# A change to a kernel

A Trainium2 kernel in Tile. Each change is traced through the code before it is run; then its result is given, and at the end why.

## The inputs

From the reference program:

~~~python
D_MODEL = 1024
BATCH = 1
SEQ = 256
DEPTH = 1
ATTN_HEADS = 8
HEAD_DIM = D_MODEL // 16
ATTN_WIDTH = ATTN_HEADS * HEAD_DIM
ROPE_DIM = HEAD_DIM // 4
ROPE_THETA = 500000.0
MOBA_BLOCK = 256
MOBA_TOP_K = 3
QUERY_CHUNK = 64
POOL_WINDOWS = (2, 4, 8, 16)
POOL_GROUPS = len(POOL_WINDOWS)
POOL_WIDTH = D_MODEL // 2
POOL_GROUP_DIM = POOL_WIDTH // POOL_GROUPS
N_BRANCHES = 2
IN_WIDTH = 3 * ATTN_WIDTH + POOL_WIDTH + N_BRANCHES * D_MODEL
D_FF = 2816
CONV_WIDTH = 3
EPS = 1e-6
NEG_INF = -1e30
kernel_name = "hybrid_moba_pool_convffn"
_drawn_inputs = setup_inputs
def setup_inputs(seed: int = 0) -> dict:
    key = jax.random.key(seed)
    ks = jax.random.split(key, 17)
    L = DEPTH
    f32 = jnp.float32
    def nrm(k, shape, scale):
        return jax.random.normal(k, shape, f32) * scale
    return {
        "x": nrm(ks[0], (BATCH, SEQ, D_MODEL), 1.0),
        "norm_mix_g": 1.0 + nrm(ks[1], (L, D_MODEL), 0.02),
        "w_in": nrm(ks[2], (L, D_MODEL, IN_WIDTH), D_MODEL ** -0.5),
        "b_gate": nrm(ks[3], (L, N_BRANCHES * D_MODEL), 0.1),
        "q_norm_g": 1.0 + nrm(ks[4], (L, HEAD_DIM), 0.02),
        "k_norm_g": 1.0 + nrm(ks[5], (L, HEAD_DIM), 0.02),
        "w_pool": nrm(ks[6], (L, POOL_GROUPS, POOL_GROUP_DIM, POOL_GROUP_DIM), POOL_GROUP_DIM ** -0.5),
        "pool_scale": 1.0 + nrm(ks[7], (L, POOL_WIDTH), 0.1),
        "w_branch_attn": nrm(ks[8], (L, ATTN_WIDTH, D_MODEL), ATTN_WIDTH ** -0.5),
        "w_branch_pool": nrm(ks[9], (L, POOL_WIDTH, D_MODEL), POOL_WIDTH ** -0.5),
        "w_out": nrm(ks[10], (L, D_MODEL, D_MODEL), D_MODEL ** -0.5),
        "norm_ffn_g": 1.0 + nrm(ks[11], (L, D_MODEL), 0.02),
        "w_up": nrm(ks[12], (L, D_MODEL, 2 * D_FF), D_MODEL ** -0.5),
        "conv_w": nrm(ks[13], (L, CONV_WIDTH, 2 * D_FF), CONV_WIDTH ** -0.5),
        "conv_b": nrm(ks[14], (L, 2 * D_FF), 0.02),
        "w_down": nrm(ks[15], (L, D_FF, D_MODEL), D_FF ** -0.5),
    }
def setup_inputs(seed=0):
    import zlib
    import numpy as np
    out = dict(_drawn_inputs(seed))
    spreads = {}
    factors = {'norm_mix_g': 4.839,
     'b_gate': 3.091,
     'q_norm_g': 8.0,
     'k_norm_g': 8.0,
     'norm_ffn_g': 4.003,
     'conv_b': 4.211}
    for name, (base, spread) in spreads.items():
        noise = np.random.default_rng([zlib.crc32(name.encode()), seed]).standard_normal(out[name].shape)
        drawn = base * np.exp(spread * noise) if base else spread * noise
        out[name] = __import__('jax').numpy.asarray(drawn.astype(out[name].dtype))
    for name, factor in factors.items():
        out[name] = (out[name] * factor).astype(out[name].dtype)
    return out
~~~

## The kernel

This version passes the check below.

~~~python
from contextlib import ExitStack
import concourse.bass as bass
import concourse.tile as tile
from concourse import mybir
from concourse.masks import make_identity
from concourse._compat import with_exitstack
F32 = mybir.dt.float32
F32R = mybir.dt.float32r
AF = mybir.ActivationFunctionType
ALU = mybir.AluOpType
AX = mybir.AxisListType
P = 128
S = 256
NT = S // P
D = 1024
KD = D // P
H = 8
DH = 64
AW = H * DH
KA = AW // P
PW = 512
NG = 4
WINDOWS = (2, 4, 8, 16)
FF = 2816
KF = FF // P
ROPE = 16
HALF = ROPE // 2
EPS = 1e-6
NEG = -1e30
CH = 2048
C_FFN = 0
C_BG = C_FFN + KD
C_PS = C_BG + 2 * KD
C_CW = C_PS + NG
C_CB = C_CW + 3 * 2 * KF
C_QG = C_CB + 2 * KF
C_KG = C_QG + DH
C_COS = C_KG + DH
C_SIN = C_COS + NT * ROPE
C_END = C_SIN + NT * ROPE
LAG = 3
WARM = 10
AHEAD = 5
@with_exitstack
def hybrid_layer_kernel(ctx: ExitStack, tc: tile.TileContext, xT_d, gmix_d, par_d, wqkv_d, wpg_d,
                        wpool_d, wba_d, wbp_d, wout_d, wup_d, wdn_d, out_d):
    nc = tc.nc
    const = ctx.enter_context(tc.tile_pool(name="const", bufs=1))
    raw_p = ctx.enter_context(tc.tile_pool(name="raw", bufs=4))
    whi_p = ctx.enter_context(tc.tile_pool(name="whi", bufs=4))
    wlo_p = ctx.enter_context(tc.tile_pool(name="wlo", bufs=4))
    act = ctx.enter_context(tc.tile_pool(name="act", bufs=1))
    mm = ctx.enter_context(tc.tile_pool(name="mm", bufs=4, space=bass.MemoryType.PSUM))
    ps2 = ctx.enter_context(tc.tile_pool(name="ps2", bufs=2, space=bass.MemoryType.PSUM))
    mixer = ExitStack()
    tmp = mixer.enter_context(tc.tile_pool(name="tmp", bufs=2))
    def bank(name):
        return mm.tile([P, 512], F32, tag="mm", name=name)
    def high(hi, src, scale=1.0):
        nc.scalar.activation(hi, src, AF.Copy, scale=scale)
    def low(lo, hi, src, scale=None):
        if scale is None:
            nc.vector.tensor_tensor(lo, src, hi.bitcast(F32), ALU.subtract)
        else:
            nc.vector.scalar_tensor_tensor(lo, src, scale, hi.bitcast(F32), ALU.mult, ALU.subtract)
    def mm3(out, st, mv, start, stop, **kw):
        (sh, sl), (mh, ml) = st, mv
        nc.tensor.matmul(out, sh, mh, start=start, stop=False, **kw)
        nc.tensor.matmul(out, sh, ml, start=False, stop=False, **kw)
        nc.tensor.matmul(out, sl, mh, start=False, stop=stop, **kw)
    order = [("q", wqkv_d[c]) for c in range(2)] + [("k", wqkv_d[2 + c]) for c in range(2)]
    order += [("v", wqkv_d[4 + c]) for c in range(2)] + [("p", wpg_d[c]) for c in range(2)]
    order += [("g", wpg_d[2 + c]) for c in range(6)] + [("pool", wpool_d)]
    order += [("g", wpg_d[2 + c]) for c in range(6, KD)]
    order += [("bp", wbp_d[c]) for c in range(2)] + [("ba", wba_d[c]) for c in range(2)]
    order += [("o", wout_d[c]) for c in range(4)]
    for i in range(KF):
        order.append(("up", wup_d[i]))
        if i >= LAG and (i - LAG) % 2 == 0:
            order.append(("dn", wdn_d[(i - LAG) // 2]))
    order += [("dn", wdn_d[c]) for c in range((KF - LAG + 1) // 2, KF // 2)]
    raws, his, los = {}, {}, {}
    loaded = [0]
    def load(parts=1, between=None):
        c = loaded[0]
        if c == len(order):
            return
        loaded[0] += 1
        name, src = order[c]
        n = src.shape[-1]
        raws[c] = raw_p.tile([P, CH], F32, tag="raw", name=f"raw_{name}{c}")
        cuts = [i * n // parts for i in range(parts + 1)] if isinstance(parts, int) else parts
        for i in range(len(cuts) - 1):
            if between:
                between(i)
            nc.sync.dma_start(out=raws[c][:, cuts[i]:cuts[i + 1]], in_=src[:, cuts[i]:cuts[i + 1]])
    pieces = []
    for c, (name, src) in enumerate(order):
        n, parts = src.shape[-1], 4 if name == "q" else 2 if src.shape[-1] == CH else 1
        pieces += [(c, slice(i * n // parts, (i + 1) * n // parts), i == 0, i == parts - 1) for i in range(parts)]
    at = [0, 0]
    def next_high():
        if at[0] < len(pieces):
            c, sl, first, _ = pieces[at[0]]
            at[0] += 1
            if first:
                his[c] = whi_p.tile([P, CH], F32R, tag="whi", name=f"hi_{order[c][0]}{c}")
                los[c] = wlo_p.tile([P, CH], F32R, tag="wlo", name=f"lo_{order[c][0]}{c}")
            high(his[c][:, sl], raws[c][:, sl])
    def next_low():
        if at[1] < at[0]:
            c, sl, _, last = pieces[at[1]]
            at[1] += 1
            low(los[c][:, sl], his[c][:, sl], raws[c][:, sl])
            if last:
                load()
    used = [0]
    def ahead(upto=0):
        next_high()
        next_low()
        if at[1] - sum(p[0] < used[0] for p in pieces) < upto:
            next_high()
            next_low()
    def chunk(name):
        c = used[0]
        used[0] += 1
        assert order[c][0] == name and all(p[0] > c for p in pieces[at[1]:]), (name, order[c][0])
        print("lead", name, c, [p[0] for p in pieces[:at[1]]].count(c+1), at[1]-len([p for p in pieces if p[0]<c]))
        return his[c], los[c]
    ones = const.tile([P, P], F32, name="ones")
    nc.vector.memset(ones, 1.0)
    gmix = const.tile([P, KD], F32, name="gmix")
    nc.scalar.dma_start(out=gmix, in_=gmix_d)
    xT = act.tile([P, KD, S], F32, name="xT")
    xhi = act.tile([P, KD, S], F32R, tag="xhi", name="xhi")
    xlo = act.tile([P, KD, S], F32R, tag="xlo", name="xlo")
    par = const.tile([P, C_END], F32, name="par")
    scrap = const.tile([P, 1], F32, name="scrap")
    nc.scalar.activation(scrap, ones[:, 0:1], AF.Copy)
    XC = ([0, 512, 1024, 2048], [0, 1024, 2048])
    for c in range(2):
        def with_x(i):
            sl = slice(4 * c + XC[c][i] // 512, 4 * c + XC[c][i + 1] // 512)
            nc.sync.dma_start(out=xT[:, sl, :], in_=xT_d[:, sl, :])
        load(XC[c], with_x)
    load(2)
    nc.sync.dma_start(out=par, in_=par_d)
    load()
    warm = bank("ps_warm")
    for i in range(WARM):
        nc.tensor.matmul(warm[:, 0:P], ones, ones, start=True, stop=True)
    ident = const.tile([P, P], F32, name="ident")
    make_identity(nc, ident)
    mhalf = const.tile([P, H], F32, name="mhalf")
    nc.gpsimd.memset(mhalf, -0.5)
    mask = const.tile([P, 3, P], F32, name="mask")
    nc.gpsimd.memset(mask, 0.0)
    nc.gpsimd.affine_select(out=mask[:, 1:3, :], in_=mask[:, 1:3, :], compare_op=ALU.is_ge, fill=NEG,
                            base=0, pattern=[[0, 2], [-1, P]], channel_multiplier=1)
    rcnt = const.tile([P, 16], F32, name="rcnt")
    nc.gpsimd.iota(rcnt, pattern=[[1, 16]], base=1, channel_multiplier=0,
                   allow_small_or_imprecise_dtypes=True)
    ssum = tmp.tile([P, S], F32, tag="ssum", bufs=1, name="ssum")
    for k in range(KD):
        if k == 0:
            nc.vector.tensor_scalar(xhi[:, k, :], xT[:, k, :], gmix[:, k:k + 1], None, op0=ALU.mult)
        else:
            high(xhi[:, k, :], xT[:, k, :], gmix[:, k:k + 1])
        low(xlo[:, k, :], xhi[:, k, :], xT[:, k, :], gmix[:, k:k + 1])
        ahead()
        if k == 0:
            nc.gpsimd.tensor_tensor(ssum, xT[:, 0, :], xT[:, 0, :], ALU.mult)
        else:
            s1 = tmp.tile([P, S], F32, tag="pl", name=f"s1_{k}")
            nc.gpsimd.tensor_tensor(s1, xT[:, k, :], xT[:, k, :], ALU.mult)
            nc.gpsimd.tensor_tensor(ssum, ssum, s1, ALU.add)
    nc.vector.reciprocal(rcnt, rcnt)
    R1 = const.tile([P, S], F32, name="R1")
    rtok1 = const.tile([P, NT], F32, name="rtok1")
    R2 = const.tile([P, S], F32, name="R2")
    rtok2 = const.tile([P, NT], F32, name="rtok2")
    diag = const.tile([P, NT, P], F32, name="diag")
    def token_rms(pr, ss, rtok, name):
        for t in range(NT):
            nc.tensor.matmul(pr[:, t:t + 1], ss[:, t * P:(t + 1) * P], ones[:, 0:1], start=True, stop=True)
        v = const.tile([P, NT], F32, name=f"var_{name}")
        nc.vector.tensor_scalar(v, pr[:, 0:NT], 1.0 / D, EPS, op0=ALU.mult, op1=ALU.add)
        nc.gpsimd.tensor_tensor(rtok, v, mhalf[:, 0:NT], ALU.pow)
    def diagonal(rtok):
        for t in range(NT):
            nc.vector.tensor_scalar(diag[:, t, :], ident, rtok[:, t:t + 1], None, op0=ALU.mult)
    def spread_rms(pb, R):
        nc.tensor.matmul(pb, ones, diag.rearrange("p t c -> p (t c)"), start=True, stop=True)
        nc.vector.tensor_copy(R, pb)
    qkT = act.tile([P, 2, KA, S], F32, tag="qk", name="qkT")
    qT, kT = qkT[:, 0], qkT[:, 1]
    vn = act.tile([P, 2 * NT, AW], F32, tag="v", name="vn")
    def project(name, hook):
        pt = [bank(f"ps_{name}{t}") for t in range(NT)]
        for k in range(KD):
            if k % 4 == 0:
                hi, lo = chunk(name)
            sl = slice((k % 4) * 512, (k % 4 + 1) * 512)
            for sx, wx in ((xhi, hi), (xlo, hi), (xhi, lo)):
                for t in range(NT):
                    nc.tensor.matmul(pt[t], sx[:, k, t * P:(t + 1) * P], wx[:, sl], start=k == 0 and sx is xhi and wx is hi,
                                     stop=k == KD - 1 and wx is lo)
            hook(k)
        return pt
    def norm_evacuate(pt, t, gcol, name):
        r = rtok1[:, t:t + 1]
        g = par[:, None, gcol:gcol + DH].to_broadcast([P, H, DH])
        p3 = pt.rearrange("p (h d) -> p h d", d=DH)
        qg = tmp.tile([P, 2, 3 * P], F32, tag="big", bufs=4, name=f"qg_{name}{t}")
        qg = qg.rearrange("p a b -> p (a b)")[:, 0:AW].rearrange("p (h d) -> p h d", d=DH)
        q2 = tmp.tile([P, H, DH], F32, tag="q2", bufs=1, name=f"q2_{name}{t}")
        nc.scalar.activation(q2, p3, AF.Square, scale=r)
        nc.vector.scalar_tensor_tensor(qg, p3, r, g, ALU.mult, ALU.mult)
        ss = tmp.tile([P, H], F32, tag="ss", name=f"ss_{name}{t}")
        nc.vector.tensor_reduce(ss, q2, axis=AX.X, op=ALU.add)
        nc.vector.tensor_scalar(ss, ss, 1.0 / DH, EPS, op0=ALU.mult, op1=ALU.add)
        rh = tmp.tile([P, H], F32, tag="rh", name=f"rh_{name}{t}")
        nc.gpsimd.tensor_tensor(rh, ss, mhalf[:, 0:H], ALU.pow)
        nc.gpsimd.tensor_tensor(qg, qg, rh[:, :, None].to_broadcast([P, H, DH]), ALU.mult)
        cos = par[:, None, C_COS + t * ROPE:C_COS + (t + 1) * ROPE].to_broadcast([P, H, ROPE])
        sin = par[:, None, C_SIN + t * ROPE:C_SIN + (t + 1) * ROPE]
        ta = tmp.tile([P, H, ROPE], F32, tag="ropea", name=f"ra_{name}{t}")
        tb = tmp.tile([P, H, ROPE], F32, tag="ropeb", name=f"rb_{name}{t}")
        nc.gpsimd.tensor_tensor(ta, qg[:, :, 0:ROPE], cos, ALU.mult)
        nc.gpsimd.tensor_tensor(tb[:, :, 0:HALF], qg[:, :, HALF:ROPE],
                                sin[:, :, 0:HALF].to_broadcast([P, H, HALF]), ALU.mult)
        nc.gpsimd.tensor_tensor(tb[:, :, HALF:ROPE], qg[:, :, 0:HALF],
                                sin[:, :, HALF:ROPE].to_broadcast([P, H, HALF]), ALU.mult)
        nc.gpsimd.tensor_tensor(qg[:, :, 0:ROPE], ta, tb, ALU.add)
        return qg
    def to_heads(qg, t, dst, name):
        pq = bank(f"ps_t{name}{t}")
        flat = qg.rearrange("p h d -> p (h d)")
        for j in range(KA):
            nc.tensor.transpose(pq[:, j * P:(j + 1) * P], flat[:, j * P:(j + 1) * P], ident)
        nc.scalar.activation(dst[:, :, t * P:(t + 1) * P], pq.rearrange("p (j c) -> p j c", c=P), AF.Copy)
    def on_q(k):
        if k % 2 == 1:
            next_high()
            if k > 1:
                next_low()
    def on_k(k):
        if k == 0:
            stat.append(ps2.tile([P, 2, 512], F32, tag="ps2", name="ps_n1"))
            token_rms(stat[0][:, 0, :], ssum, rtok1, "n1")
        if k % 2 == 1:
            ahead()
        if k == 1:
            diagonal(rtok1)
            qg.append(norm_evacuate(ptq[0], 0, C_QG, "q"))
        if k == 3:
            qg.append(norm_evacuate(ptq[1], 1, C_QG, "q"))
        if k == 5:
            spread_rms(stat[0][:, 1, 0:S], R1)
    def on_v(k):
        if k % 2 == 1:
            ahead()
        if k == 1:
            kg.append(norm_evacuate(ptk[0], 0, C_KG, "k"))
        if k == 3:
            kg.append(norm_evacuate(ptk[1], 1, C_KG, "k"))
    qg, kg, stat = [], [], []
    ptq = project("q", on_q)
    ptk = project("k", on_k)
    ptv = project("v", on_v)
    for t in range(NT):
        nc.scalar.activation(vn[:, t, :], ptv[t], AF.Copy, scale=rtok1[:, t:t + 1])
    for t in range(NT):
        to_heads(qg[t], t, qT, "q")
    due = {}
    clock = [0]
    def later(n, fn, *args):
        due.setdefault(clock[0] + n, []).append((fn, args))
    def tick():
        clock[0] += 1
        for fn, args in due.pop(clock[0], []):
            fn(*args)
    def feature_tile(w, c, name):
        hi, lo = w
        ps = bank(f"ps_{name}")
        for k in range(KD):
            sl = slice(k * 256 + c * P, k * 256 + (c + 1) * P)
            mm3(ps[:, 0:S], (hi[:, sl], lo[:, sl]), (xhi[:, k, :], xlo[:, k, :]), k == 0, k == KD - 1)
        return ps
    poolh = act.tile([P, NG, S], F32R, tag="poolh", name="poolh")
    pooll = act.tile([P, NG, S], F32R, tag="pooll", name="pooll")
    PAD = 16
    def pool_group(g, ps):
        w = WINDOWS[g]
        u = tmp.tile([P, PAD + S], F32, tag="pu", name=f"pu{g}")
        nc.gpsimd.memset(u[:, 0:PAD], 0.0)
        nc.vector.tensor_tensor(u[:, PAD:], ps[:, 0:S], R1, ALU.mult)
        cur, step = u, 1
        while step < w:
            nxt = tmp.tile([P, PAD + S], F32, tag=f"pw{step % 3}", bufs=2, name=f"pw{g}_{step}")
            nc.gpsimd.tensor_copy(nxt[:, 0:step], cur[:, 0:step])
            nc.gpsimd.tensor_tensor(nxt[:, step:], cur[:, step:], cur[:, 0:PAD + S - step], ALU.add)
            cur, step = nxt, 2 * step
        later(2, pool_mean, g, u, cur)
    def pool_mean(g, u, cur):
        w = WINDOWS[g]
        pl = tmp.tile([P, S], F32, tag="pl", name=f"pl{g}")
        nc.vector.scalar_tensor_tensor(pl, cur[:, PAD:], 1.0 / w, u[:, PAD:], ALU.mult, ALU.subtract)
        fix = tmp.tile([P, 16], F32, tag="fix", name=f"fix{g}")
        nc.vector.tensor_tensor(fix[:, 0:w - 1], cur[:, PAD:PAD + w - 1], rcnt[:, 0:w - 1], ALU.mult)
        nc.vector.tensor_tensor(pl[:, 0:w - 1], fix[:, 0:w - 1], u[:, PAD:PAD + w - 1], ALU.subtract)
        high(poolh[:, g, :], pl)
        later(1, low, pooll[:, g, :], poolh[:, g, :], pl)
    for b in range(2):
        w = chunk("p")
        for c in range(2):
            ps = feature_tile(w, c, f"u{b}{c}")
            tick()
            ahead()
            pool_group(2 * b + c, ps)
        if b == 0:
            for t in range(NT):
                to_heads(kg[t], t, kT, "k")
    ath = act.tile([P, KA, S], F32R, tag="ath", name="ath")
    atl = act.tile([P, KA, S], F32R, tag="atl", name="atl")
    gates = act.tile([P, 2 * KD, S], F32, name="gates")
    def scores(hp):
        ps = ps2.tile([P, 2, 512], F32, tag="ps2", name=f"ps_s{hp}")
        for j in range(2):
            rows = slice(j * DH, (j + 1) * DH)
            nc.tensor.matmul(ps[:, j, 0:S], qT[rows, hp, P:S], kT[rows, hp, :], start=True, stop=True)
            nc.tensor.matmul(ps[:, j, S:S + P], qT[rows, hp, 0:P], kT[rows, hp, 0:P], start=True, stop=True)
        sm = tmp.tile([P, 2, 3 * P], F32, tag="big", bufs=4, name=f"sm{hp}")
        nc.vector.tensor_tensor(sm, ps[:, :, 0:3 * P],
                                mask.rearrange("p a b -> p (a b)")[:, None, :].to_broadcast([P, 2, 3 * P]), ALU.add)
        mx = tmp.tile([P, 2, 2], F32, tag="mx", name=f"mx{hp}")
        nc.vector.tensor_reduce(mx[:, 1, :], sm[:, :, 0:S], axis=AX.X, op=ALU.max)
        nc.vector.tensor_reduce(mx[:, 0, :], sm[:, :, S:3 * P], axis=AX.X, op=ALU.max)
        nc.vector.tensor_scalar(mx, mx, -(DH ** -0.5), None, op0=ALU.mult)
        sums = tmp.tile([P, 2, 2], F32, tag="sums", name=f"sums{hp}")
        for j in range(2):
            for t, cols in ((1, slice(0, S)), (0, slice(S, 3 * P))):
                nc.scalar.activation(sm[:, j, cols], sm[:, j, cols], AF.Exp, bias=mx[:, t, j:j + 1],
                                     scale=DH ** -0.5, accum_out=sums[:, t, j:j + 1])
        later(3, weigh, hp, sm, sums)
    def weigh(hp, sm, sums):
        pp = ps2.tile([P, 2, 512], F32, tag="ps2", name=f"ps_p{hp}")
        for j in range(2):
            for b in range(3):
                nc.tensor.transpose(pp[:, j, b * P:(b + 1) * P], sm[:, j, b * P:(b + 1) * P], ident)
        rs = tmp.tile([P, 2, 2], F32, tag="rs", name=f"rs{hp}")
        nc.vector.reciprocal(rs, sums)
        pT = tmp.tile([P, 2, 3 * P], F32, tag="big", bufs=4, name=f"pT{hp}")
        nc.scalar.activation(pT, pp[:, :, 0:3 * P], AF.Copy)
        later(1, values, hp, pT, rs)
    def values(hp, pT, rs):
        po = bank(f"ps_o{hp}")
        pov = po[:, 0:2 * P].rearrange("p (t j d) -> p t j d", t=2, j=2)
        for j in range(2):
            h = 2 * hp + j
            cs = slice(h * DH, (h + 1) * DH)
            nc.tensor.matmul(pov[:, 0, j, :], pT[:, j, S:3 * P], vn[:, 0, cs], start=True, stop=True)
            nc.tensor.matmul(pov[:, 1, j, :], pT[:, j, 0:P], vn[:, 0, cs], start=True, stop=False)
            nc.tensor.matmul(pov[:, 1, j, :], pT[:, j, P:S], vn[:, 1, cs], start=False, stop=True)
        an = tmp.tile([P, 2, 2, DH], F32, tag="an", name=f"an{hp}")
        nc.vector.tensor_tensor(an, pov, rs[:, :, :, None].to_broadcast([P, 2, 2, DH]), ALU.mult)
        later(1, heads_out, hp, an)
    def heads_out(hp, an):
        pa = bank(f"ps_a{hp}")
        for t in range(NT):
            nc.tensor.transpose(pa[:, t * P:(t + 1) * P], an[:, t].rearrange("p j d -> p (j d)"), ident)
        high(ath[:, hp, :], pa[:, 0:S])
        low(atl[:, hp, :], ath[:, hp, :], pa[:, 0:S])
    def sigmoids(*fs):
        for f in fs:
            nc.scalar.activation(gates[:, f, :], gates[:, f, :], AF.Sigmoid, bias=par[:, C_BG + f:C_BG + f + 1])
    def pool_maps():
        wph, wpl = chunk("pool")
        for i in range(2):
            pm = bank(f"ps_m{i}")
            for g in (2 * i, 2 * i + 1):
                sl = slice(g * P, (g + 1) * P)
                mm3(pm[:, (g % 2) * S:(g % 2 + 1) * S], (wph[:, sl], wpl[:, sl]),
                    (poolh[:, g, :], pooll[:, g, :]), True, True)
            later(1 + i, pool_scaled, i, pm)
    def pool_scaled(i, pm):
        for g in (2 * i, 2 * i + 1):
            o = pm[:, (g % 2) * S:(g % 2 + 1) * S]
            high(poolh[:, g, :], o, par[:, C_PS + g:C_PS + g + 1])
        for g in (2 * i, 2 * i + 1):
            o = pm[:, (g % 2) * S:(g % 2 + 1) * S]
            low(pooll[:, g, :], poolh[:, g, :], o, par[:, C_PS + g:C_PS + g + 1])
    for n in range(2 * KD):
        if n % 4 == 0:
            scores(n // 4)
        if n == 12:
            pool_maps()
            ahead()
        b, c = n // 2, n % 2
        if c == 0:
            w = chunk("g")
        ps = feature_tile(w, c, f"g{n}")
        tick()
        ahead(AHEAD if n % 2 else 0)
        nc.vector.tensor_tensor(gates[:, n, :], ps[:, 0:S], R1, ALU.mult)
        if n == 2 * KD - 2:
            sigmoids(*range(KD, n + 1))
    sigmoids(2 * KD - 1)
    def branch(src, oph, opl, j, w):
        hi, lo = w
        ps = bank(f"ps_b{src}{j}")
        for k in range(4):
            sl = slice(k * 512 + (j % 4) * P, k * 512 + (j % 4 + 1) * P)
            mm3(ps[:, 0:S], (hi[:, sl], lo[:, sl]), (oph[:, k, :], opl[:, k, :]), k == 0, k == 3)
        return ps
    for j in range(KD):
        if j % 4 == 0:
            w = chunk("bp")
        ps = branch("p", poolh, pooll, j, w)
        if j % 2 == 1:
            tick()
            ahead()
        if j in (4, 6):
            ahead()
        sigmoids(j)
        nc.vector.tensor_tensor(gates[:, KD + j, :], ps[:, 0:S], gates[:, KD + j, :], ALU.mult)
    mixer.close()
    tmp = ctx.enter_context(tc.tile_pool(name="ffn", bufs=2))
    mh = act.tile([P, KD, S], F32R, tag="qk", name="mh")
    ml = act.tile([P, KD, S], F32R, tag="v", name="ml")
    pend = []
    for j in range(KD):
        if j % 4 == 0:
            w = chunk("ba")
        ps = branch("a", ath, atl, j, w)
        if j in (1, 3):
            ahead()
        nc.vector.tensor_tensor(gates[:, j, :], ps[:, 0:S], gates[:, j, :], ALU.mult)
        nc.gpsimd.tensor_tensor(gates[:, j, :], gates[:, j, :], gates[:, KD + j, :], ALU.add)
        high(mh[:, j, :], gates[:, j, :])
        if j:
            low(ml[:, j - 1, :], mh[:, j - 1, :], gates[:, j - 1, :])
    low(ml[:, KD - 1, :], mh[:, KD - 1, :], gates[:, KD - 1, :])
    hhi = act.tile([P, KD, S], F32R, tag="xhi", name="hhi")
    hlo = act.tile([P, KD, S], F32R, tag="xlo", name="hlo")
    ss2 = tmp.tile([P, S], F32, tag="ss2", bufs=1, name="ss2")
    def tile_part(w, opers, c, ps, ks):
        hi, lo = w
        oph, opl = opers
        for k in ks:
            sl = slice(k * 256 + c * P, k * 256 + (c + 1) * P)
            mm3(ps[:, 0:S], (hi[:, sl], lo[:, sl]), (oph[:, k, :], opl[:, k, :]), k == 0, k == KD - 1)
    def residual(j, ps):
        nc.vector.tensor_tensor(xT[:, j, :], ps[:, 0:S], xT[:, j, :], ALU.add)
        high(hhi[:, j, :], xT[:, j, :], par[:, C_FFN + j:C_FFN + j + 1])
        s2 = tmp.tile([P, S], F32, tag="s2", name=f"s2_{j}")
        nc.scalar.activation(s2, xT[:, j, :], AF.Square)
        if j == 0:
            nc.gpsimd.tensor_copy(ss2, s2)
        else:
            nc.gpsimd.tensor_tensor(ss2, ss2, s2, ALU.add)
        low(hlo[:, j, :], hhi[:, j, :], xT[:, j, :], par[:, C_FFN + j:C_FFN + j + 1])
    for b in range(4):
        w = chunk("o")
        ps = [bank(f"ps_out{b}{c}") for c in range(2)]
        if b == 0:
            for ks in (range(KD - 1), range(KD - 1, KD)):
                for c in range(2):
                    tile_part(w, (mh, ml), c, ps[c], ks)
            ahead()
            residual(0, ps[0])
            ahead()
            residual(1, ps[1])
        else:
            for c in range(2):
                tile_part(w, (mh, ml), c, ps[c], range(KD))
                ahead()
                residual(2 * b + c, ps[c])
    acch, accl = {}, {}
    def taps(u, f, c):
        cw = [par[:, C_CW + j * 2 * KF + f:C_CW + j * 2 * KF + f + 1] for j in range(3)]
        nc.vector.scalar_tensor_tensor(c[:, 1:S], u[:, 0:S - 1], cw[1], c[:, 1:S], ALU.mult, ALU.add)
        nc.vector.scalar_tensor_tensor(c[:, 2:S], u[:, 0:S - 2], cw[0], c[:, 2:S], ALU.mult, ALU.add)
    def normed(ps, f, name):
        u = tmp.tile([P, S], F32, tag="u", bufs=4, name=f"u_{name}")
        nc.vector.tensor_tensor(u, ps[:, 0:S], R2, ALU.mult)
        c = tmp.tile([P, S], F32, tag="cv", bufs=5, name=f"c_{name}")
        cw = par[:, C_CW + 2 * 2 * KF + f:C_CW + 2 * 2 * KF + f + 1]
        nc.scalar.activation(c, u, AF.Identity, scale=cw, bias=par[:, C_CB + f:C_CB + f + 1])
        return u, c
    def gate_done(i, uc):
        taps(uc[0], i, uc[1])
        nc.scalar.activation(uc[1], uc[1], AF.Silu)
    def value_done(i, g, uc):
        taps(uc[0], KF + i, uc[1])
        nc.vector.tensor_tensor(uc[1], g[1], uc[1], ALU.mult)
        acch[i] = tmp.tile([P, S], F32R, tag="ah", bufs=LAG + 2, name=f"ah{i}")
        accl[i] = tmp.tile([P, S], F32R, tag="al", bufs=LAG + 2, name=f"al{i}")
        high(acch[i], uc[1])
        return uc[1]
    acc = []
    wd = {}
    def down(i, ms):
        if i % 2 == 0 and i // 2 not in wd:
            wd[i // 2] = chunk("dn")
        hi, lo = wd[i // 2]
        for m in ms:
            sl = slice((i % 2) * D + m * P, (i % 2) * D + (m + 1) * P)
            o = acc[m // 4][:, (m // 2) % 2, (m % 2) * S:(m % 2 + 1) * S]
            first = i == 0 and m % 2 == 0
            nc.tensor.matmul(o, hi[:, sl], acch[i], start=first, stop=False, skip_group_check=True)
            nc.tensor.matmul(o, hi[:, sl], accl[i], start=False, stop=False, skip_group_check=True)
            nc.tensor.matmul(o, lo[:, sl], acch[i], start=False, stop=i == KF - 1, skip_group_check=True)
    def finish(i, act_i):
        low(accl[i], acch[i], act_i)
    def up_tile(w, c, i):
        ps = bank(f"ps_up{i}_{c}")
        tile_part(w, (hhi, hlo), c, ps, range(KD))
        return ps
    w0 = chunk("up")
    ps0 = [bank(f"ps_up0_{c}") for c in range(2)]
    for ks in (range(KD - 1), range(KD - 1, KD)):
        for c in range(2):
            tile_part(w0, (hhi, hlo), c, ps0[c], ks)
    stat = ps2.tile([P, 2, 512], F32, tag="ps2", name="ps_n2")
    token_rms(stat[:, 0, :], ss2, rtok2, "n2")
    ahead()
    w = chunk("up")
    ps = [bank("ps_up1_0")]
    tile_part(w, (hhi, hlo), 0, ps[0], range(4))
    diagonal(rtok2)
    spread_rms(stat[:, 1, 0:S], R2)
    tile_part(w, (hhi, hlo), 0, ps[0], range(4, KD))
    ug = normed(ps0[0], 0, "g0")
    uv = normed(ps0[1], KF, "v0")
    gate_done(0, ug)
    done = value_done(0, ug, uv)
    for i in range(1, KF):
        if i > 1:
            w = chunk("up")
            ps = [up_tile(w, 0, i)]
        ug = normed(ps[0], i, f"g{i}")
        if i > 1:
            ahead()
        finish(i - 1, done)
        ps.append(up_tile(w, 1, i))
        uv = normed(ps[1], KF + i, f"v{i}")
        gate_done(i, ug)
        ahead()
        if i >= LAG:
            if i == LAG:
                acc += [ps2.tile([P, 2, 512], F32, tag="ps2", name=f"ps_d{n}") for n in range(2)]
            down(i - LAG, range(KD))
            ahead(AHEAD)
        done = value_done(i, ug, uv)
    finish(KF - 1, done)
    for i in range(KF - LAG, KF - 2):
        down(i, range(KD))
        ahead()
        ahead()
    for b in (0, 2, 1, 3):
        for i in (KF - 2, KF - 1):
            down(i, (2 * b, 2 * b + 1))
        o = tmp.tile([P, 2, S], F32, tag="o", bufs=2, name=f"o{b}")
        nc.vector.tensor_tensor(o, acc[b // 2][:, b % 2, :].rearrange("p (a s) -> p a s", a=2),
                                xT[:, 2 * b:2 * b + 2, :], ALU.add)
        nc.sync.dma_start(out=out_d[:, 2 * b:2 * b + 2, :], in_=o)
    last = {}
    for i in nc.cur_bb.bb.instructions:
        if i.engine in last:
            tc.add_manual_dep(i, last[i.engine].name,
                              mybir.DependencyInfo(mybir.DependencyClass.NoSync, mybir.DependencyReason.DATA),
                              reason="program order")
        last[i.engine] = i
def _tiles(np, w, cols):
    k, n = w.shape
    return w.reshape(k // P, P, n // cols, cols).transpose(2, 1, 0, 3)
def _layout(np, x, norm_mix_g, w_in, b_gate, q_norm_g, k_norm_g, w_pool, pool_scale, w_branch_attn,
            w_branch_pool, w_out, norm_ffn_g, w_up, conv_w, conv_b, w_down):
    def cols(v):
        return v.reshape(-1, P).T
    def every(v):
        return np.broadcast_to(v.reshape(1, -1), (P, v.size))
    w_in = w_in[0]
    wqkv = _tiles(np, w_in[:, :3 * AW], 512).reshape(3, P, 2, CH).transpose(0, 2, 1, 3).reshape(6, P, CH)
    wpg = _tiles(np, w_in[:, 3 * AW:], 256).reshape(-1, P, CH)
    up = w_up[0].reshape(D, 2, KF, P).transpose(0, 2, 1, 3).reshape(D, 2 * FF)
    f = np.float32
    inv = np.power(f(500000.0), -(np.arange(HALF, dtype=f) / f(HALF))).astype(f)
    ang = np.arange(S, dtype=f)[:, None] * inv[None, :]
    cos, sin = np.cos(ang).astype(f), np.sin(ang).astype(f)
    cc = np.concatenate([cos, cos], 1).reshape(NT, P, ROPE).transpose(1, 0, 2).reshape(P, -1)
    ss = np.concatenate([-sin, sin], 1).reshape(NT, P, ROPE).transpose(1, 0, 2).reshape(P, -1)
    par = np.concatenate([cols(norm_ffn_g[0]), cols(b_gate[0]), cols(pool_scale[0]),
                          cols(conv_w[0]), cols(conv_b[0]),
                          every(q_norm_g[0]), every(k_norm_g[0]), cc, ss], axis=1)
    return {
        "xT": x[0].T.reshape(KD, P, S).transpose(1, 0, 2),
        "gmix": cols(norm_mix_g[0]),
        "par": par,
        "wqkv": wqkv,
        "wpg": wpg,
        "wpool": w_pool[0].transpose(1, 0, 2).reshape(P, NG * P),
        "wba": _tiles(np, w_branch_attn[0], 512).reshape(2, P, CH),
        "wbp": _tiles(np, w_branch_pool[0], 512).reshape(2, P, CH),
        "wout": _tiles(np, w_out[0], 256).reshape(4, P, CH),
        "wup": _tiles(np, up, 256).reshape(KF, P, CH),
        "wdn": w_down[0].reshape(KF // 2, 2, P, D).transpose(0, 2, 1, 3).reshape(KF // 2, P, CH),
    }
def kernel(**inputs):
    import numpy as np
    import concourse.bacc as bacc
    from concourse.bass_utils import run_bass_kernel_spmd
    nc = bacc.Bacc("TRN2", target_bir_lowering=False, num_devices=1)
    arrays, args = {}, []
    for name, a in _layout(np, **{k: np.asarray(v) for k, v in inputs.items()}).items():
        a = np.ascontiguousarray(a)
        arrays[f"in_{name}"] = a
        args.append(nc.dram_tensor(f"in_{name}", a.shape, mybir.dt.from_np(a.dtype), kind="ExternalInput").ap())
    args.append(nc.dram_tensor("out_T", (P, KD, S), F32, kind="ExternalOutput").ap())
    with tile.TileContext(nc) as tc:
        hybrid_layer_kernel(tc, *args)
    r = run_bass_kernel_spmd(nc, [arrays], core_ids=[0])
    got = r.results[0]["out_T"]
    return np.ascontiguousarray(got.transpose(2, 1, 0).reshape(1, S, D))
~~~

## The check

Each version is built for the chip and then run in the instruction-level simulator with its race detector on. The run must end, and the outputs must be finite and agree with the reference within bounds. A version can fail by a data race, a semaphore race, a deadlock, NaN or inf, wrong values, a read of memory that it has not written, or a refusal by the build. The simulator fills memory that was never written with NaN and refuses most reads of bytes that still belong to an earlier tile. Tile gives a tile its slot at its first write; tiles of one tag take their slots in the order in which the code first writes them, while other ready work may be reordered; a deadlock over slots is found when the kernel is built.

## Change 1, to the kernel above

~~~diff
--- before.py
+++ after.py
@@ -41,14 +41,16 @@
 LAG = 3
 WARM = 10
 AHEAD = 5
+WBUFS = 4
+RAWBUFS = 4
 @with_exitstack
 def hybrid_layer_kernel(ctx: ExitStack, tc: tile.TileContext, xT_d, gmix_d, par_d, wqkv_d, wpg_d,
                         wpool_d, wba_d, wbp_d, wout_d, wup_d, wdn_d, out_d):
     nc = tc.nc
     const = ctx.enter_context(tc.tile_pool(name="const", bufs=1))
-    raw_p = ctx.enter_context(tc.tile_pool(name="raw", bufs=4))
-    whi_p = ctx.enter_context(tc.tile_pool(name="whi", bufs=4))
-    wlo_p = ctx.enter_context(tc.tile_pool(name="wlo", bufs=4))
+    raw_p = ctx.enter_context(tc.tile_pool(name="raw", bufs=RAWBUFS))
+    whi_p = ctx.enter_context(tc.tile_pool(name="whi", bufs=WBUFS))
+    wlo_p = ctx.enter_context(tc.tile_pool(name="wlo", bufs=WBUFS))
     act = ctx.enter_context(tc.tile_pool(name="act", bufs=1))
     mm = ctx.enter_context(tc.tile_pool(name="mm", bufs=4, space=bass.MemoryType.PSUM))
     ps2 = ctx.enter_context(tc.tile_pool(name="ps2", bufs=2, space=bass.MemoryType.PSUM))
@@ -70,8 +72,8 @@
         nc.tensor.matmul(out, sl, mh, start=False, stop=stop, **kw)
     order = [("q", wqkv_d[c]) for c in range(2)] + [("k", wqkv_d[2 + c]) for c in range(2)]
     order += [("v", wqkv_d[4 + c]) for c in range(2)] + [("p", wpg_d[c]) for c in range(2)]
-    order += [("g", wpg_d[2 + c]) for c in range(6)] + [("pool", wpool_d)]
-    order += [("g", wpg_d[2 + c]) for c in range(6, KD)]
+    order += [("g", wpg_d[2 + c]) for c in range(5)] + [("pool", wpool_d)]
+    order += [("g", wpg_d[2 + c]) for c in range(5, KD)]
     order += [("bp", wbp_d[c]) for c in range(2)] + [("ba", wba_d[c]) for c in range(2)]
     order += [("o", wout_d[c]) for c in range(4)]
     for i in range(KF):
@@ -99,16 +101,21 @@
         n, parts = src.shape[-1], 4 if name == "q" else 2 if src.shape[-1] == CH else 1
         pieces += [(c, slice(i * n // parts, (i + 1) * n // parts), i == 0, i == parts - 1) for i in range(parts)]
     at = [0, 0]
+    spent = set()
+    def oldest():
+        return next((c for c in range(len(order)) if c not in spent), len(order))
     def next_high():
         if at[0] < len(pieces):
             c, sl, first, _ = pieces[at[0]]
+            if c - oldest() >= WBUFS:
+                return
             at[0] += 1
             if first:
                 his[c] = whi_p.tile([P, CH], F32R, tag="whi", name=f"hi_{order[c][0]}{c}")
                 los[c] = wlo_p.tile([P, CH], F32R, tag="wlo", name=f"lo_{order[c][0]}{c}")
             high(his[c][:, sl], raws[c][:, sl])
-    def next_low():
-        if at[1] < at[0]:
+    def next_low(eager=False):
+        if at[1] < at[0] - 1 or at[0] == len(pieces) > at[1] or (at[1] < at[0] and eager):
             c, sl, _, last = pieces[at[1]]
             at[1] += 1
             low(los[c][:, sl], his[c][:, sl], raws[c][:, sl])
@@ -124,6 +131,7 @@
     def chunk(name):
         c = used[0]
         used[0] += 1
+        spent.update(i for i in range(c) if order[i][0] != "dn")
         assert order[c][0] == name and all(p[0] > c for p in pieces[at[1]:]), (name, order[c][0])
         print("lead", name, c, [p[0] for p in pieces[:at[1]]].count(c+1), at[1]-len([p for p in pieces if p[0]<c]))
         return his[c], los[c]
@@ -167,7 +175,8 @@
         else:
             high(xhi[:, k, :], xT[:, k, :], gmix[:, k:k + 1])
         low(xlo[:, k, :], xhi[:, k, :], xT[:, k, :], gmix[:, k:k + 1])
-        ahead()
+        next_high()
+        next_low(eager=True)
         if k == 0:
             nc.gpsimd.tensor_tensor(ssum, xT[:, 0, :], xT[:, 0, :], ALU.mult)
         else:
@@ -371,29 +380,31 @@
             nc.tensor.transpose(pa[:, t * P:(t + 1) * P], an[:, t].rearrange("p j d -> p (j d)"), ident)
         high(ath[:, hp, :], pa[:, 0:S])
         low(atl[:, hp, :], ath[:, hp, :], pa[:, 0:S])
-    def sigmoids(*fs):
-        for f in fs:
+    waiting = list(range(KD, 2 * KD)) + list(range(KD))
+    def sigmoids(n):
+        for _ in range(min(n, len(waiting))):
+            f = waiting.pop(0)
             nc.scalar.activation(gates[:, f, :], gates[:, f, :], AF.Sigmoid, bias=par[:, C_BG + f:C_BG + f + 1])
     def pool_maps():
         wph, wpl = chunk("pool")
+        pm = ps2.tile([P, 2, 512], F32, tag="ps2", name="ps_m")
+        for g in range(NG):
+            sl = slice(g * P, (g + 1) * P)
+            mm3(pm[:, g // 2, (g % 2) * S:(g % 2 + 1) * S], (wph[:, sl], wpl[:, sl]),
+                (poolh[:, g, :], pooll[:, g, :]), True, True)
         for i in range(2):
-            pm = bank(f"ps_m{i}")
-            for g in (2 * i, 2 * i + 1):
-                sl = slice(g * P, (g + 1) * P)
-                mm3(pm[:, (g % 2) * S:(g % 2 + 1) * S], (wph[:, sl], wpl[:, sl]),
-                    (poolh[:, g, :], pooll[:, g, :]), True, True)
-            later(1 + i, pool_scaled, i, pm)
-    def pool_scaled(i, pm):
-        for g in (2 * i, 2 * i + 1):
-            o = pm[:, (g % 2) * S:(g % 2 + 1) * S]
+            later(1 + i, pool_scaled, pm, (2 * i, 2 * i + 1))
+    def pool_scaled(pm, gs):
+        for g in gs:
+            o = pm[:, g // 2, (g % 2) * S:(g % 2 + 1) * S]
             high(poolh[:, g, :], o, par[:, C_PS + g:C_PS + g + 1])
-        for g in (2 * i, 2 * i + 1):
-            o = pm[:, (g % 2) * S:(g % 2 + 1) * S]
+        for g in gs:
+            o = pm[:, g // 2, (g % 2) * S:(g % 2 + 1) * S]
             low(pooll[:, g, :], poolh[:, g, :], o, par[:, C_PS + g:C_PS + g + 1])
     for n in range(2 * KD):
         if n % 4 == 0:
             scores(n // 4)
-        if n == 12:
+        if n == 10:
             pool_maps()
             ahead()
         b, c = n // 2, n % 2
@@ -403,9 +414,8 @@
         tick()
         ahead(AHEAD if n % 2 else 0)
         nc.vector.tensor_tensor(gates[:, n, :], ps[:, 0:S], R1, ALU.mult)
-        if n == 2 * KD - 2:
-            sigmoids(*range(KD, n + 1))
-    sigmoids(2 * KD - 1)
+        if n >= 2 * KD - 2:
+            sigmoids(3)
     def branch(src, oph, opl, j, w):
         hi, lo = w
         ps = bank(f"ps_b{src}{j}")
@@ -422,7 +432,7 @@
             ahead()
         if j in (4, 6):
             ahead()
-        sigmoids(j)
+        sigmoids(2)
         nc.vector.tensor_tensor(gates[:, KD + j, :], ps[:, 0:S], gates[:, KD + j, :], ALU.mult)
     mixer.close()
     tmp = ctx.enter_context(tc.tile_pool(name="ffn", bufs=2))
@@ -452,14 +462,16 @@
             mm3(ps[:, 0:S], (hi[:, sl], lo[:, sl]), (oph[:, k, :], opl[:, k, :]), k == 0, k == KD - 1)
     def residual(j, ps):
         nc.vector.tensor_tensor(xT[:, j, :], ps[:, 0:S], xT[:, j, :], ALU.add)
-        high(hhi[:, j, :], xT[:, j, :], par[:, C_FFN + j:C_FFN + j + 1])
+        g = par[:, C_FFN + j:C_FFN + j + 1]
+        high(hhi[:, j, :], xT[:, j, :], g)
         s2 = tmp.tile([P, S], F32, tag="s2", name=f"s2_{j}")
         nc.scalar.activation(s2, xT[:, j, :], AF.Square)
         if j == 0:
             nc.gpsimd.tensor_copy(ss2, s2)
         else:
             nc.gpsimd.tensor_tensor(ss2, ss2, s2, ALU.add)
-        low(hlo[:, j, :], hhi[:, j, :], xT[:, j, :], par[:, C_FFN + j:C_FFN + j + 1])
+        ahead(AHEAD)
+        low(hlo[:, j, :], hhi[:, j, :], xT[:, j, :], g)
     for b in range(4):
         w = chunk("o")
         ps = [bank(f"ps_out{b}{c}") for c in range(2)]
@@ -467,14 +479,11 @@
             for ks in (range(KD - 1), range(KD - 1, KD)):
                 for c in range(2):
                     tile_part(w, (mh, ml), c, ps[c], ks)
-            ahead()
             residual(0, ps[0])
-            ahead()
             residual(1, ps[1])
         else:
             for c in range(2):
                 tile_part(w, (mh, ml), c, ps[c], range(KD))
-                ahead()
                 residual(2 * b + c, ps[c])
     acch, accl = {}, {}
     def taps(u, f, c):
@@ -511,6 +520,8 @@
             nc.tensor.matmul(o, hi[:, sl], acch[i], start=first, stop=False, skip_group_check=True)
             nc.tensor.matmul(o, hi[:, sl], accl[i], start=False, stop=False, skip_group_check=True)
             nc.tensor.matmul(o, lo[:, sl], acch[i], start=False, stop=i == KF - 1, skip_group_check=True)
+        if i % 2 == 1 and len(ms) == KD:
+            spent.add(next(c for c in his if his[c] is hi))
     def finish(i, act_i):
         low(accl[i], acch[i], act_i)
     def up_tile(w, c, i):
@@ -527,10 +538,10 @@
     ahead()
     w = chunk("up")
     ps = [bank("ps_up1_0")]
-    tile_part(w, (hhi, hlo), 0, ps[0], range(4))
+    tile_part(w, (hhi, hlo), 0, ps[0], range(6))
     diagonal(rtok2)
     spread_rms(stat[:, 1, 0:S], R2)
-    tile_part(w, (hhi, hlo), 0, ps[0], range(4, KD))
+    tile_part(w, (hhi, hlo), 0, ps[0], range(6, KD))
     ug = normed(ps0[0], 0, "g0")
     uv = normed(ps0[1], KF, "v0")
     gate_done(0, ug)
~~~

### Trace

1. The hunks in diff order.
   - `WBUFS = 4` and `RAWBUFS = 4` name the old depths of pools `raw`, `whi`, `wlo`.
   - `order` puts "pool" after five "g" chunks, at index 13.
   - `spent`/`oldest()` guard `next_high`, and `next_low` now lags one piece unless `eager`.
   - `chunk` fills `spent`, and the x loop uses `next_low(eager=True)`.
   - `sigmoids` becomes a queue over `gates`.
   - `pool_maps` moves to n == 10 and takes a two-bank `ps2` tile instead of two `mm` banks.
   - `residual` calls `ahead(AHEAD)` before the `hlo` low, and the outer `ahead()` calls go.
   - `down` adds a finished "dn" chunk to `spent`.
   - `tile_part` for `ps_up1_0` splits at 6 instead of 4.

2. Chunk names against use. Indices are q 0-1, k 2-3, v 4-5, p 6-7, g 8-12, pool 13, g 14-16, bp 17-18, ba 19-20, o 21-24. The g loop takes 8..12 at n = 0,2,4,6,8. `pool_maps` at n = 10 takes 13, then `chunk("g")` takes 14, and n = 12 and 14 take 15 and 16. Sources are wpg 2..6 and 7..9, eight in all. The names agree.

3. Can the assert in `chunk` fire now that `next_low` lags and the guard can stop `next_high`? Pieces through chunk c number 4, 8, 10, ... 22 at c = 8, 30 at c = 12, 31 at 13, then 2c+5, and 119 in total. With `at` as (highs, lows), the x loop ends at (8,8).
   - `on_q` gives (9,8), (10,9), (11,10), (12,11). Chunk 2 needs 10.
   - Project k ends (16,15), where chunk 4 needs 14. Project v ends (20,19), where chunk 6 needs 18. The p loop ends (24,23), where chunk 8 needs 22.

4. The g loop.
   - n=0: (25,24). n=1: (27,26). n=2: (28,27). n=3: (30,29). n=4: (31,30).
   - n=5: chunk 14 minus oldest 10 is 4, so highs stop and lows stay at 30.
   - n=6, chunk 11 (need 28): (32,31). n=7: (33,32). n=8 (need 30): (34,33). n=9: (35,34).
   - `chunk("pool")` needs 31 and has 34. Its `ahead()` gives (36,35), and chunk 14 needs 33.
   - n=10 gives (37,36), n=11 (39,38), n=12 (40,39), n=13 (41,40), n=14 (42,41), n=15 (43,42).
   Every need is covered.

5. From bp to o.
   - Chunk 17 needs 39 and has 42. j=1,3,4,5 lead to (47,46); j=6 and 7 are stopped (22-18 = 4). Chunk 18 needs 41.
   - ba: chunk 19 needs 43; j=1,3 give (49,48). Chunk 20 needs 45.
   - o: chunk 21 needs 47 and has 48, a margin of one piece. The two residuals give (51,50) and (53,52). Chunk 22 needs 49, then (55,54). Chunk 23 needs 51, then (57,56). Chunk 24 needs 53, then (59,58).
   The lost `ahead()` calls are made good by `ahead(AHEAD)`.

6. The FFN. Chunk 25 needs 55. `ahead()` gives (60,59), chunk 26 needs 57, i=1 gives (61,60), and chunk 27 needs 59. i=2 gives (63,62), chunk 28 needs 61, and i=3 gives (65,64).
   - `chunk("dn")` 29 needs 63; then (67,66). i=4: chunk 30 needs 65; two calls give (69,68), down(1) adds 29 to `spent`, then (71,70).
   - i=5: chunk 31 needs 67, (73,72); dn 32 needs 69, (75,74).
   - i=6: chunk 33 needs 71. Chunk 36 minus oldest 32 is 4, so it is stopped until down(3) frees 32, then (77,76).
   - i=7: chunk 34 needs 73, (79,78); dn 35 needs 75, (81,80).
   Two iterations add 6 pieces and three chunks, so i=21 meets chunk 55 (need 115) at (119,118).

7. Would the final low stay one behind? `at[0] == len(pieces) > at[1]` opens it, giving 119 at i=21. dn 56 needs 117 and dn 57 needs 119. The closing half-width `down` calls fail `len(ms) == KD`, so they add nothing to `spent`. For the full-width calls, `his[c] is hi` finds the same object that `chunk` returned. No assert fires.

8. Can a high wait for a weight slot whose readers come later in program order? A high on c needs c-4 in `spent`. `chunk(c)` marks lower non-dn chunks, whose matmuls have all been written by then: 12 after n=9, 13 after `pool_maps`, 25 after both `ps0` tiles, 28 after `up_tile(w, 1, 3)`. A dn chunk is marked only after its odd `down`. `raws[c]` exists because `load()` for c follows the last low of c-4. Every slot wait points backwards, and the program-order chain keeps that order. This closes the deadlock question.

9. `ps2` order: n1, s0, p0, s1, p1, s2 (n=8), m (n=10), p2 (tick 15, in n=10), s3 (n=12), p3. m takes the slot of p1, which `pT` copied earlier. p2 takes that of s2, read by the `sm` add. s3 follows m's readers at ticks 15 and 16 (n=10, 11). PSUM stays at 4 + 2x2 = 8 banks.

10. Are the pool operands ready at n=10? The last group issues at clock 4, its mean at 6 and its low at 7, which is n=2. In each bank of `pm` the group at columns 0:256 completes before the next one starts. The Trainium skill's PSUM page says a starting matmul clears bits, not data, so the finished group survives. Scaling writes `poolh[:, g]` after all the map matmuls in order, a tracked write-after-read. Two engines in one bank are serialised by Tile's tracking within the tensor.

11. Sigmoids. n=14 does gates 8,9,10 and n=15 does 11,12,13, with gate 15 written just before. j=0 does 14,15 ahead of its multiply; j=1..4 do 0..7. The queue has 16 entries, pops are capped by `min`, and each gate is done once. Gates 0..7 are first used in the ba loop. No gate is used raw or treated twice.

12. Residual and split. `g` is still the same `par` column, and the `hlo` low still comes before its o-loop successor uses `hhi`/`hlo` at chunk 25. range(6) plus range(6,8) covers k once, start at 0 and stop at 7. `diagonal` and `spread_rms` write `diag` and the stat bank ahead of `normed` reading `R2`. No operand changes engine or dtype, and no SBUF pool grows.

13. The riskiest new point is the thinner lead on weight pieces, one piece at chunk 21 and exactly at the end for dn 57. It is closed by `at[0] == len(pieces) > at[1]` and by the count in steps 3 to 7. The moved `ps2` tile rotates with only backward waits. No fault was found, so the forecast is a pass.

Verdict before the run: it passes the check (chance of passing: 93 in 100).

### Result

The version passed the check.

## Why change 1 passed

A near version deadlocked:

~~~text
DeadlockException: Deadlock detected!
Tile hi_dn29_1955 (needed by I-1957, InstActivation from kernel.py::60) is waiting for a slot of tag 'whi' of pool 'whi' (bufs=4); all of that tag's slots are held by hi_up25_1769, hi_up26_1807, hi_up27_1847, hi_up28_1885.
Tile raw_up33_2112 (needed by I-2113, InstDMACopy from kernel.py::96) is waiting for a slot of tag 'raw' of pool 'raw' (bufs=4); all of that tag's slots are held by raw_dn29_1811, raw_dn32_1959, raw_up30_1851, raw_up31_1889.
If the tiles on a line above must be live at the same time, raise bufs= for their tag or give some of them another tag.
  line 621, in kernel: with tile.TileContext(nc) as tc:
~~~

From that version to this one (the hunks that bear on the fault; 8 others are left out):

~~~diff
--- before.py
+++ after.py
@@ -42,4 +42,6 @@
 WARM = 10
 AHEAD = 5
+WBUFS = 4
+RAWBUFS = 4
 @with_exitstack
 def hybrid_layer_kernel(ctx: ExitStack, tc: tile.TileContext, xT_d, gmix_d, par_d, wqkv_d, wpg_d,
@@ -100,7 +102,12 @@
         pieces += [(c, slice(i * n // parts, (i + 1) * n // parts), i == 0, i == parts - 1) for i in range(parts)]
     at = [0, 0]
+    spent = set()
+    def oldest():
+        return next((c for c in range(len(order)) if c not in spent), len(order))
     def next_high():
         if at[0] < len(pieces):
             c, sl, first, _ = pieces[at[0]]
+            if c - oldest() >= WBUFS:
+                return
             at[0] += 1
             if first:
@@ -125,4 +132,5 @@
         c = used[0]
         used[0] += 1
+        spent.update(i for i in range(c) if order[i][0] != "dn")
         assert order[c][0] == name and all(p[0] > c for p in pieces[at[1]:]), (name, order[c][0])
         print("lead", name, c, [p[0] for p in pieces[:at[1]]].count(c+1), at[1]-len([p for p in pieces if p[0]<c]))
@@ -468,12 +480,9 @@
                 for c in range(2):
                     tile_part(w, (mh, ml), c, ps[c], ks)
-            ahead()
             residual(0, ps[0])
-            ahead()
             residual(1, ps[1])
         else:
             for c in range(2):
                 tile_part(w, (mh, ml), c, ps[c], range(KD))
-                ahead(7)
                 residual(2 * b + c, ps[c])
     acch, accl = {}, {}
@@ -512,4 +521,6 @@
             nc.tensor.matmul(o, hi[:, sl], accl[i], start=False, stop=False, skip_group_check=True)
             nc.tensor.matmul(o, lo[:, sl], acch[i], start=False, stop=i == KF - 1, skip_group_check=True)
+        if i % 2 == 1 and len(ms) == KD:
+            spent.add(next(c for c in his if his[c] is hi))
     def finish(i, act_i):
         low(accl[i], acch[i], act_i)
~~~

The easiest place to break was a `high` traced before the matmuls that free its weight slot. `whi` has four slots, so chunk 29 takes chunk 25's slot, and the code chains each engine in program order (`reason="program order"`).

Replaying the near version's counters, the calls `ahead(7)` reach 62 highs at b = 3, c = 1 of the o loop. The 62nd piece is chunk 29's first. That `high` sits on ScalarE before `residual(7, ...)`, whose `high(hhi[:, j, :], ...)` the up25 matmuls need. Those matmuls alone free the slot: a cycle. The message agrees: `hi_dn29_1955` waits while `hi_up25_1769` to `hi_up28_1885` hold all four. The `raw_up33_2112` wait likely follows from it.

In this version `if c - oldest() >= WBUFS: return` stops it. In b = 3 `oldest()` is 24, so chunk 28 is refused (28-24 = 4) and the counter stays at 59 highs. Chunk 29 waits until `chunk("up")` for chunk 26 marks 25 spent, after both `ps0` tiles are traced. "dn" chunks are marked only after their odd full-width `down`. The counts still satisfy the `chunk` assert. The deciding rule, slot reuse against program order, comes from the code and the message.

The trace in hindsight. The forecast was right. Step 8 decided it, with the counts of steps 3 to 7: a high on chunk c needs c-4 in `spent`, whose matmuls are already written. Recounted, 119 pieces in all, (43,42) after the g loop, (47,46) after bp, (59,58) after o, (75,74) after i=5 and 119 lows at i=21 all hold; so do the `ps2` rotation of step 9 and the 16 gates of step 11. One word of step 7 is off: the closing `down` calls take two of the eight `m` blocks, a quarter of the width and not half; they still fail `len(ms) == KD`, so its conclusion stands. Step 13 ranked the thin lead above the slot order, but step 8 had closed the latter. The pass settles for the checker the doubts on the assert, slots, `ps_m` bank use and sigmoid order; a chip was not run.

To carry over. When conversions into rotating buffers are issued ahead of use in a kernel chained to program order, replay the issue counters and check that each new tile comes after the last reader of the tile `bufs` earlier, especially where a larger look-ahead crosses a phase boundary.
